# A change to a kernel

A Trainium2 kernel in raw Bass. Each change is traced through the code before it is run; then its result is given, and at the end why.

## The inputs

From the reference program:

~~~python
D_MODEL = 1024
BATCH = 1
SEQ = 1024
DEPTH = 1
D_MIX = D_MODEL
D_CONV = D_MIX // 2
CONV_GROUPS = 8
D_GLA = D_MIX - D_CONV
GLA_HEADS = 4
HEAD_V = D_GLA // GLA_HEADS
HEAD_K = HEAD_V // 2
D_GLA_K = GLA_HEADS * HEAD_K
GATE_RANK = 16
GATE_NORMALIZER = 16.0
CHUNK = 64
D_FF = 2816
CONV_WIDTH = 3
EPS = 1e-6
SPLIT_SIZES = (D_CONV, D_CONV, D_CONV,
               D_GLA_K, D_GLA_K, D_GLA, D_GLA,
               GATE_RANK, GATE_RANK)
D_IN = sum(SPLIT_SIZES)
N_MIXERS = 2
RMS_EPS = 1e-6
MLA_HEADS = 8
QK_NOPE_DIM = 128
QK_ROPE_DIM = 64
V_HEAD_DIM = 128
Q_LORA_RANK = 384
KV_LORA_RANK = 256
ROPE_THETA = 10000.0
Q_BLOCK = 128
MLA_WIDTH = MLA_HEADS * V_HEAD_DIM
MLA_QK_DIM = QK_NOPE_DIM + QK_ROPE_DIM
MLA_IN_WIDTH = Q_LORA_RANK + KV_LORA_RANK + QK_ROPE_DIM + MLA_WIDTH
HYENA_WIDTH = D_MODEL
HYENA_ORDER = 2
SHORT_CONV = 3
POS_EMB_DIM = 33
POS_BANDS = (POS_EMB_DIM - 1) // 2
FILTER_HIDDEN = 64
N_DIRS = 2
DECAY_TARGET = 1e-2
FAST_DECAY_PCT = 0.3
def setup_inputs(seed=0):
    out = dict(first_inputs(seed))
    for name, value in second_inputs(seed + 1).items():
        if name != "x":
            out[name + "_2"] = value
    return out
def setup_inputs(seed=0):
    import zlib
    import numpy as np
    out = dict(_drawn_inputs(seed))
    spreads = {}
    factors = {'gate_bias_fwd': 4.613,
     'gate_bias_bwd': 4.299,
     'l0_norm_2': 8.0,
     'l0_q_norm_2': 8.0,
     'l0_kv_norm_2': 8.0,
     'final_norm_2': 5.9}
    for name, (base, spread) in spreads.items():
        noise = np.random.default_rng([zlib.crc32(name.encode()), seed]).standard_normal(out[name].shape)
        drawn = base * np.exp(spread * noise) if base else spread * noise
        out[name] = jnp.asarray(drawn.astype(out[name].dtype))
    for name, factor in factors.items():
        out[name] = (out[name] * factor).astype(out[name].dtype)
    return out
~~~

## The kernel

This version passes the check below. Parts that the changes do not touch are left out, as marked.

~~~python
from contextlib import ExitStack
import concourse.bass as bass
from concourse import mybir
ACT = mybir.ActivationFunctionType
ALU = mybir.AluOpType
AX = mybir.AxisListType
F32 = mybir.dt.float32
F32R = mybir.dt.float32r
U8 = mybir.dt.uint8
P = 128
T = 1024
HT = 512
D = 1024
KT = D // P
TT = T // P
FF = 2816
FT = FF // P
HEADS = 4
CH = 64
NCH = T // CH
DMA = 16
# ... lines 22 to 26 left out
CT = QT + KVT
SOFT = (P + ROPE) ** -0.5
RING = 3
STG = 2
U_CONV = 13
U_OUT = 25
U_FF = 33
U_LOOP = U_FF + 4
# ... lines 35 to 37 left out
NU = 133
C_PRE, C_POST, C_FPRE, C_FPOST, C_L0, C_FIN = (KT * n for n in range(6))
C_CN = 6 * KT
C_HN = C_CN + CT
# ... lines 42 to 45 left out
NC = C_LOW + 1
def block_kernel(nc, xT, w_units, cols, w_gate, cos_t, sin_t, ident_t, mask_t, outT):
    ctx = ExitStack()
    with ctx:
        def sem(name):
            return ctx.enter_context(nc.semaphore(name))
# ... lines 52 to 56 left out
        mix = nc.dram_tensor("mix", (12 * P, T), F32, kind="Internal").ap()
# ... lines 58 to 61 left out
        col = sb("col", [P, NC])
        idn = sb("idn", [P, P])
# ... lines 64 to 69 left out
        rstd = sb("rstd", [P, T])
        root = sb("root", [P, T])
        sq = sb("sq", [P, 2, T])
        stat = sb("stat", [P, 4, 4])
        xin, = over(("xin", [P, KT, T], F32))
        spill, sgo, gc, gb, conv, prod = over(
            ("spill", [P, 3, T], F32), ("sgo", [P, T], F32), ("gc", [P, T], F32), ("gb", [P, T], F32),
            ("conv", [P, T], F32), ("prod", [P, T + 2], F32))
        qd, kd, vt, _s, scf, scb, ty, qk1 = over(
# ... lines 79 to 86 left out
        ybh, ybl, qk0, ko, kot, vv, spv1 = over(
            ("ybh", [P, 4, T], F32R), ("ybl", [P, 4, T], F32R), ("qk0", [P, 2, T], F32), ("ko", [P, T], F32),
            ("kot", [P, T], F32), ("vv", [P, 2, T], F32), ("spv1", [P, NCH, P], F32))
        pth, ptl, vh, vl, pp = over(
            ("pth", [P, TT, HT], F32R), ("ptl", [P, TT, HT], F32R), ("vh", [P, TT, 2 * P], F32R),
            ("vl", [P, TT, 2 * P], F32R), ("pp", [P, 4, T], F32))
        y3, res = over(("y3", [P, KT, T], F32), ("res", [P, KT, T], F32))
        sb("region2", [P, 16 * T])
        yah, yal, cum, m01, lr, wg = over(
            ("yah", [P, 4, T], F32R), ("yal", [P, 4, T], F32R), ("cum", [P, HEADS, T], F32),
            ("m01", [P, T], F32), ("lr", [32, T], F32), ("wg", [32, HEADS, P], F32))
        _y, _z, spv0, sc0, dec = over(
            ("pad3", [P, 8, T], F32), ("pad4", [P, HEADS, T], F32), ("spv0", [P, NCH, P], F32),
            ("sc0", [P, T], F32), ("dec", [P, 2, NCH], F32))
        _w, xr = over(("pad5", [P, 12, T], F32), ("xr", [P, 2, T], F32))
        ah, al, cc, uu = over(("ah", [P, 4, T], F32R), ("al", [P, 4, T], F32R), ("cc", [P, 2, T], F32),
                              ("uu", [P, 2, T + 2], F32))
        kph, kpl, cost, sint, cl, cq, acc = over(
            ("kph", [P, T], F32R), ("kpl", [P, T], F32R), ("cost", [P, T], F32), ("sint", [P, T], F32),
            ("cl", [P, CT, T], F32R), ("cq", [P, CT, T], F32), ("acc", [P, T], F32))
        _a, _b, knh, knl, rope, qhi = over(
            ("pad6", [P, 4, T], F32), ("pad7", [P, CT, T], F32), ("knh", [P, 2, T], F32R),
# ... lines 109 to 114 stand in the diff
            return psum[:, 2 * n:2 * n + 2, :].rearrange("p a b -> p (a b)")
        def head_parts(k):
            if k < CT:
                return ch[:, k, :], cl[:, k, :]
            if k < CT + 2:
                return knh[:, k - CT, :], knl[:, k - CT, :]
            return kph[:, :], kpl[:, :]
        def chunk_kv(c):
            q = c // 2
            return bank(4 + 2 * (c % 2) + q // 4)[:, q % 4 * P:q % 4 * P + P]
        w_loaded = [sem(f"w_loaded{i}") for i in range(STG)]
        w_high, w_split = sem("w_high"), sem("w_split")
        unit_done = sem("unit_done")
        col_in, const_in, x_in = sem("col_in"), sem("const_in"), [sem(f"x_in{k}") for k in range(KT)]
        ones_set, m01_set, pad_set = sem("ones_set"), sem("m01_set"), sem("pad_set")
        mask_set = sem("mask_set")
        h_hi, h_lo, sq_ready, sq_used = sem("h_hi"), sem("h_lo"), sem("sq_ready"), sem("sq_used")
        root_ready, rstd_ready, evac = sem("root_ready"), sem("rstd_ready"), sem("evac")
        go_silu, spilled = sem("go_silu"), [sem(f"spilled{j}") for j in range(3)]
        gate_done, gate_fn, la_ready, cum_ready = sem("gate_done"), sem("gate_fn"), sem("la_ready"), sem("cum_ready")
# ... lines 135 to 141 stand in the diff
        sc_ready, o_done, osq_ready, osum_done = sem("sc_ready"), sem("o_done"), sem("osq_ready"), sem("osum_done")
        oroot, o_norm, yb_hi, yb_lo = sem("oroot"), sem("o_norm"), sem("yb_hi"), sem("yb_lo")
        acc_step, half_sum, half_root, half_rstd = sem("acc_step"), sem("half_sum"), sem("half_root"), sem("half_rstd")
        half_tile = sem("half_tile")
        xr_in, res_scaled, res_ready, res_out = [sem("xr_in0"), sem("xr_in1")], sem("res_scaled"), sem("res_ready"), sem("res_out")
        yo_zero, up_evac, tap_sum = sem("yo_zero"), sem("up_evac"), sem("tap_sum")
        act_silu, a_mul, a_hi, a_lo = sem("act_silu"), sem("a_mul"), sem("a_hi"), sem("a_lo")
        down_done, down_evac = sem("down_done"), sem("down_evac")
        rope_in, rope_part, kp_sum, kp_hi, kp_lo = sem("rope_in"), sem("rope_part"), sem("kp_sum"), sem("kp_hi"), sem("kp_lo")
        csq_ready, cacc_step, csum_done, c_root, c_rstd = sem("csq_ready"), sem("cacc_step"), sem("csum_done"), sem("c_root"), sem("c_rstd")
        c_norm, c_hi, c_lo = sem("c_norm"), sem("c_hi"), sem("c_lo")
        gate_silu, gate_out = sem("gate_silu"), [sem(f"gate_out{j}") for j in range(3)]
        piece_done, piece_hi, piece_out = sem("piece_done"), sem("piece_hi"), sem("piece_out")
        qp_part, qp_sum, qp_hi, qp_lo = sem("qp_part"), sem("qp_sum"), sem("qp_hi"), sem("qp_lo")
        s_done, s_max, s_bias, s_exp = sem("s_done"), sem("s_max"), sem("s_bias"), sem("s_exp")
        s_inv, p_ready, t_done, pt_hi, pt_lo = sem("s_inv"), sem("p_ready"), sem("t_done"), sem("pt_hi"), sem("pt_lo")
        pv_done, og_ready = sem("pv_done"), sem("og_ready")
        gate_in, head_out = [sem(f"gate_in{g}") for g in range(2)], [sem(f"head_out{g}") for g in range(2)]
        o_in, oh_ready, ol_ready = [sem("o_in0"), sem("o_in1")], sem("oh_ready"), sem("ol_ready")
        res_in, half_done, y_scaled = [sem(f"res_in{m}") for m in range(KT)], sem("half_done"), sem("y_scaled")
        fin_half, out_half = sem("fin_half"), sem("out_half")
        fsq_ready, facc_step, fin_ready, out_done = sem("fsq_ready"), sem("facc_step"), sem("fin_ready"), sem("out_done")
        block = ctx.enter_context(nc.Block())
        def wait(eng, s, v):
            if not isinstance(v, int) or v > 0:
                eng.wait_ge(s, v)
        PIECES = (
# ... lines 169 to 171 left out
        AHEAD = ("K0", "K1", "N0", "R0")
        PAIR = len(PIECES[0]) + len(PIECES[1])
        def pieces(pair, par, step, place, last):
            base, found = pair * PAIR + (len(AHEAD) + len(PIECES[0]) * par), []
            for j, (at, where, kind, bk) in enumerate(PIECES[par]):
                if (at, where) == (step, place) and not (last and par and kind in AHEAD):
                    before = max((k + 1 for k in range(j) if PIECES[par][k][3] == bk), default=bk - 7)
                    found.append((base + j, kind, bk, base + before))
            return found
        def out_of_6(pair, par, step):
            last = max(j for j, p in enumerate(PIECES[par]) if p[0] <= step and p[3] == 6)
            return pair * PAIR + (len(AHEAD) + len(PIECES[0]) * par) + last + 1
        @block.sync
        def _(sync):
            def load(u, s, reuse):
                if reuse is not None:
                    sync.wait_ge(w_split, reuse)
# ... lines 189 to 198 stand in the diff
                sync.wait_ge(fin_half, k + 1)
                sync.dma_start(outT[k, :, 0:HT], y3[:, k, 0:HT]).then_inc(out_half, DMA)
            sync.wait_ge(out_half, KT * DMA)
        @block.gpsimd
        def _(pool):
            pool.memset(ones[:, :], 1.0)
            pool.memset(epsc[:, :], EPS).then_inc(ones_set, 1)
            pool.memset(m01[:, :], 1.0).then_inc(m01_set, 1)
            pool.wait_ge(m01_set, 1)
            chunks = m01[:, :].rearrange("p (n c) -> p n c", c=CH)
            pool.memset(chunks[0:CH, :, 0:1], 0.0).then_inc(m01_set, 1)
            pool.wait_ge(m01_set, 2)
            pool.memset(chunks[CH:P, :, CH - 1:CH], 0.0).then_inc(m01_set, 1)
            pool.wait_ge(m01_set, 3)
            def split(u, s, slot_, loaded, used):
                pool.wait_ge(w_loaded[s], loaded)
                if used is not None:
                    pool.wait_ge(unit_done, used)
                pool.tensor_tensor(wh[:, slot_], wstage[:, s], ones[:, :].unsqueeze(1).to_broadcast([P, 8, P]),
                                   ALU.mult).then_inc(w_high, 1)
# ... lines 219 to 233 stand in the diff
                pool.tensor_tensor(y3[:, k, 0:HT], y3[:, k, 0:HT], rstd[:, 0:HT], ALU.mult).then_inc(fin_half, 1)
        @block.tensor
        def _(pe):
            SPLIT = ((wh, 0), (wh, 1), (wl, 0))
            def products(out, wslot, b, x, xk, start, stop):
                for n, (w, part) in enumerate(SPLIT):
                    for half in range(2):
                        t = slice(half * HT, half * HT + HT)
                        mm = pe.matmul(out[:, t], w[:, wslot, b, :], x[part][:, xk, t],
                                       start=start and n == 0, stop=stop and n == 2)
                return mm
            def unit(out, wslot, x):
                for k in range(KT):
                    mm = products(out, wslot, k, x, k, k == 0, k == KT - 1)
                mm.then_inc(unit_done, 1)
            def first_units(wslots, n):
                for k in range(KT):
                    pe.wait_ge(h_lo, n * KT + k + 1)
                    for j, wslot in enumerate(wslots):
                        mm = products(slot(j), wslot, k, (hh, hl), k, k == 0, k == KT - 1)
                        if k == KT - 1:
                            mm.then_inc(unit_done, 1)
                    pe.wait_ge(sq_ready, n * KT + k + 1)
                    sums(slot(3), sq[:, k % 2, :], k == 0, k == KT - 1).then_inc(sq_used, 1)
# ... lines 258 to 267 left out
            pe.wait_ge(w_split, 1)
            first_units((0,), 0)
            def spilled_units(i):
                for j in range(3):
                    pe.wait_ge(w_split, i * 3 + (j + 2))
                    if isinstance(i, int):
                        if j == 2:
                            pe.wait_ge(evac, 1)
                    else:
                        pe.wait_ge(evac, i * 3 + (j - 1))
                    unit(slot((1 + j) % 3), (1 + j) % 3, H)
            spilled_units(0)
            with pe.Fori(1, 4) as i:
                spilled_units(i)
            pe.wait_ge(const_in, 3 * DMA)
            for g in range(HEADS):
                pe.wait_ge(evac, 11 + g)
                for half in range(2):
                    t = slice(half * HT, half * HT + HT)
                    mm = pe.matmul(slot((13 + g) % 3)[:, t], wg[:, g, :], lr[:, t], start=True, stop=True)
                mm.then_inc(gate_done, 1)
            with pe.Fori(0, 4) as j:
                for r in range(3):
# ... lines 291 to 330 stand in the diff
                pe.wait_ge(state_step, 30 * (h + 1))
                if h:
                    pe.wait_ge(oroot, h)
                for n in range(TT):
                    tok = slice(n * P, (n + 1) * P)
                    pe.matmul(slot(0)[:, tok], vv[:, h % 2, tok], sc[:, tok], start=n % 4 == 0, stop=False,
                              skip_group_check=True)
                    for c in (2 * n, 2 * n + 1):
                        tok = slice(c * CH, (c + 1) * CH)
# ... lines 340 to 369 stand in the diff
                t = slice(half * HT, half * HT + HT)
                for k, (x, xk) in enumerate(Y):
                    if half and k == KT // 2:
                        pe.wait_ge(acc_step, KT)
                        sum_half(0, 6)
                    for n, (w, part) in enumerate(SPLIT):
                        mm = pe.matmul(bank(4 + half), w[:, (U_FF - 1) % RING, k, :], x[part][:, xk, t],
                                       start=k == 0 and n == 0, stop=k == KT - 1 and n == 2)
                mm.then_inc(unit_done if half else half_done, 1)
            pe.wait_ge(acc_step, KT + 1)
            sum_half(1, 7)
            pe.wait_ge(w_split, U_FF + 2)
            pe.wait_ge(evac, 37)
            pe.wait_ge(half_root, 2)
            first_units((U_FF % RING, (U_FF + 1) % RING), 1)
            for j in range(2, 4):
                pe.wait_ge(w_split, U_FF + j + 1)
                if j == 3:
                    pe.wait_ge(root_ready, 2)
                unit(slot(j), (U_FF + j) % RING, H)
            def down(base, buf, groups, wslot=(U_LOOP + 4) % RING):
                pe.wait_ge(w_split, base + 2)
                pe.wait_ge(a_lo, groups * 2 + 2)
                for m in range(KT):
                    if not isinstance(groups, int) or groups or m >= 2:
# ... lines 395 to 400 left out
                    else:
                        mm.then_inc(unit_done, 2)
            def ff_group(i, d, first):
                base = i * 12 + (U_LOOP + 6 * d)
                for j in range(4):
                    pe.wait_ge(w_split, base + (j + 1))
# ... lines 407 to 414 left out
            pe.wait_ge(w_split, U_L0)
# ... lines 416 to 470 left out
            def piece(number, kind, bk, out_before, pair, par):
# ... lines 472 to 484 left out
                else:
                    for n in range(2):
                        tok = slice((2 * half + n) * P, (2 * half + n + 1) * P)
# ... lines 488 to 525 left out
            def head_pair(pair, first, last):
                for par in range(2):
                    for n in range(8):
                        scores(pair, par, n)
                        before = (pair, 0) if par else (pair - 1, 1)
# ... lines 531 to 596 left out
        def _(act):
            act.dma_start(col[:, :], cols).then_inc(col_in, DMA)
# ... lines 599 to 601 left out
            act.dma_start(idn[:, :], ident_t).then_inc(const_in, DMA)
            act.dma_start(rstd[:, 0:2 * P], mask_t).then_inc(const_in, DMA)
            def high_and_square(src, gain, n, k):
                act.activation(hh[:, k, :], src, ACT.Copy, scale=col[:, gain + k:gain + k + 1]).then_inc(h_hi, 1)
                if n * KT + k >= 2:
                    act.wait_ge(sq_used, n * KT + k - 1)
                act.activation(sq[:, k % 2, :], src, ACT.Square).then_inc(sq_ready, 1)
            def take_root(out, src, count, done, signal):
                act.activation(out, src, ACT.Sqrt, bias=epsc[:, :], scale=1.0 / count).then_inc(signal, 1)
            def half_roots(half, n, count):
                act.wait_ge(half_sum, count)
                take_root(root[:, half * HT:half * HT + HT], bank(n), D, None, half_root)
# ... lines 614 to 619 left out
            take_root(root[:, :], slot(3), D, None, root_ready)
            def spills(i):
                for j in range(3):
                    act.wait_ge(evac, i * 3 + (j + 2))
# ... lines 624 to 626 left out
                    act.dma_start(mix[bass.ds(i * (3 * P) + j * P, P), :], spill[:, j, :]).then_inc(spilled[j], DMA)
            with act.Fori(0, 4) as i:
                spills(i)
            act.wait_ge(rstd_ready, 1)
            for g in range(HEADS):
                z = sq[:, g % 2, :]
                act.wait_ge(evac, 14 + g)
                if g:
                    act.wait_ge(la_ready, g)
                act.activation(root[:, :], z, ACT.Abs).then_inc(gate_fn, 1)
                act.wait_ge(gate_fn, 3 * g + 1)
# ... lines 638 to 712 stand in the diff
                act.wait_ge(unit_done, m + (U_OUT + 1))
                act.activation(yo[:, m, :], slot((b + 1) % 3), ACT.Copy)
                if not isinstance(m, int) or m >= 2:
                    act.wait_ge(acc_step, m - 1)
                act.activation(sq[:, b % 2, :], slot((b + 1) % 3), ACT.Square).then_inc(evac, 1)
            act.wait_ge(yb_lo, HEADS)
            for m in range(KT - 1):
                out_tile(m, m)
            for half in range(2):
                t = slice(half * HT, half * HT + HT)
                act.wait_ge(*((unit_done, U_FF) if half else (half_done, 1)))
                act.activation(yo[:, KT - 1, t], bank(4 + half), ACT.Copy)
                if half == 0:
                    act.wait_ge(acc_step, KT - 2)
                act.activation(sq[:, 1, t], bank(4 + half), ACT.Square).then_inc(evac if half else half_tile, 1)
# ... lines 728 to 738 left out
            def ff_pair(p, b):
# ... lines 740 to 742 left out
                act.activation(ah[:, b, :], cc[:, 1, :], ACT.Copy).then_inc(a_hi, 1)
            ff_pair(0, 0)
            ff_pair(1, 1)
            def ff_group(i, d, first):
                for j in range(2):
                    if not first:
                        act.wait_ge(unit_done, i * 12 + (U_LOOP + 6 * d - 6 + 0))
# ... lines 750 to 814 left out
            def normalise(pair, par, n):
                c = pair * 16 + (8 * par + n)
                act.wait_ge(s_inv, c + 1)
                act.activation(pp[:, n % 4, :], pp[:, n % 4, :], ACT.Copy,
                               scale=stat[:, n % 4, 3:4]).then_inc(p_ready, 1)
# ... lines 820 to 848 left out
            def head_pair(pair, first, last):
                for par in range(2):
                    before = (pair, 0) if par else (pair - 1, 1)
# ... lines 852 to 904 left out
            for m in range(KT - 1):
# ... lines 906 to 909 left out
                act.activation(y3[:, m, :], y3[:, m, :], ACT.Copy,
                               scale=col[:, C_FIN + m:C_FIN + m + 1]).then_inc(y_scaled, 1)
            for half in range(2):
# ... lines 913 to 916 left out
                act.activation(y3[:, KT - 1, t], y3[:, KT - 1, t], ACT.Copy,
                               scale=col[:, C_FIN + KT - 1:C_FIN + KT]).then_inc(y_scaled, 1)
# ... lines 919 to 924 left out
        def _(dve):
# ... lines 926 to 952 left out
            def spills(i):
                for j in range(3):
                    dve.wait_ge(unit_done, i * 3 + (j + 2))
# ... lines 956 to 962 left out
            for g in range(HEADS):
                z = sq[:, g % 2, :]
                dve.wait_ge(gate_done, g + 1)
                dve.tensor_scalar(z, slot((13 + g) % 3), col[:, C_BIAS + g:C_BIAS + g + 1], None,
                                  ALU.add).then_inc(evac, 1)
                dve.wait_ge(gate_fn, 3 * g + 3)
                dve.scalar_tensor_tensor(z, z, 0.0, root[:, :], ALU.min, ALU.subtract).then_inc(la_ready, 1)
                dve.wait_ge(la_ready, g + 1)
                dve.tensor_tensor_scan(cum[0:CH, g, :], m01[0:CH, :], z[0:CH, :], 0.0, ALU.mult,
                                       ALU.add).then_inc(cum_ready, 1)
                dve.tensor_tensor_scan(cum[CH:P, g, ::-1], m01[CH:P, ::-1], z[CH:P, ::-1], 0.0, ALU.mult,
                                       ALU.add).then_inc(cum_ready, 1)
            dve.wait_ge(pad_set, 1)
            with dve.Fori(0, 4) as j:
                tap = lambda n: col[:, bass.ds(j * 3 + (C_CA + n), 1)]
                dve.wait_ge(unit_done, j * 3 + (U_CONV + 1))
                scaled(gc[:, :], slot(2), evac)
                dve.wait_ge(unit_done, j * 3 + (U_CONV + 2))
                scaled(prod[:, 1:T + 1], slot(0), evac)
                dve.wait_ge(evac, j * 3 + 19)
                dve.tensor_tensor(prod[:, 1:T + 1], prod[:, 1:T + 1], gc[:, :], ALU.mult).then_inc(prod_ready, 1)
                dve.wait_ge(prod_ready, j + 1)
                dve.wait_ge(conv_mid, j + 1)
                dve.scalar_tensor_tensor(conv[:, :], prod[:, 0:T], tap(0), conv[:, :], ALU.mult,
                                         ALU.add).then_inc(conv_sum, 1)
                dve.wait_ge(conv_sum, j * 3 + 1)
                dve.scalar_tensor_tensor(conv[:, :], prod[:, 2:T + 2], tap(2), conv[:, :], ALU.mult,
                                         ALU.add).then_inc(conv_sum, 1)
                dve.wait_ge(unit_done, j * 3 + (U_CONV + 3))
                scaled(gb[:, :], slot(1), evac)
                dve.wait_ge(evac, j * 3 + 20)
                dve.wait_ge(conv_sum, j * 3 + 2)
                dve.tensor_tensor(conv[:, :], conv[:, :], gb[:, :], ALU.mult).then_inc(conv_sum, 1)
                dve.wait_ge(ya_hi, j + 1)
                dve.tensor_tensor(yal[:, j, :], conv[:, :], f32(yah[:, j, :]), ALU.subtract).then_inc(ya_lo, 1)
            dve.memset(scf[:, :], 0.0)
            dve.memset(scb[:, :], 0.0)
            dve.wait_ge(unit_done, U_OUT)
            for spv in (spv0, spv1):
                dve.memset(spv[0:CH, 0, :], 0.0)
# ... lines 1003 to 1026 stand in the diff
                if h or s:
                    dve.wait_ge(sc_ready, 2 * h + s)
                dve.copy_predicated(scf[:, :], mask[:, 0, :], bank(2))
                dve.copy_predicated(scb[:, :], mask[:, 1, :], bank(3)).then_inc(sc_masked, 1)
                dve.wait_ge(sc_masked, 2 * h + s + 1)
                dve.tensor_tensor(sc[:, s * HT:(s + 1) * HT], scf[:, :], scb[:, :], ALU.add).then_inc(sc_ready, 1)
            def states(h):
                spv = (spv0, spv1)[h % 2]
                dve.wait_ge(kv_done, h + 1)
                if h >= 2:
                    dve.wait_ge(o_done, h - 1)
                for n in range(NCH - 1):
                    for way, rows, c, to in ((0, slice(0, CH), n, n + 1),
                                             (1, slice(CH, P), NCH - 1 - n, NCH - 2 - n)):
                        if n:
                            dve.wait_ge(state_step, 30 * h + 2 * (n - 1) + way + 1)
                        dve.scalar_tensor_tensor(spv[rows, to, :], spv[rows, c, :],
# ... lines 1044 to 1074 stand in the diff
                    dve.tensor_copy(out, src).then_inc(signal, 1)
                else:
                    dve.wait_ge(signal, count)
                    dve.tensor_tensor(out, out, src, ALU.add).then_inc(signal, 1)
            for m in range(KT - 1):
                dve.wait_ge(evac, 30 + m)
                add_squares(root[:, :], sq[:, m % 2, :], m, acc_step, m)
            dve.wait_ge(acc_step, KT - 1)
            for half in range(2):
                t = slice(half * HT, half * HT + HT)
                dve.wait_ge(*((evac, 37) if half else (half_tile, 1)))
                dve.tensor_tensor(root[:, t], root[:, t], sq[:, 1, t], ALU.add).then_inc(acc_step, 1)
                half_inverse(half, 1 + half)
            def residual(n, post, gain):
                for k in range(KT + 1):
                    if k < KT:
                        c = (n - 1) * KT + k
                        dve.scalar_tensor_tensor(yo[:, k, :], yo[:, k, :], col[:, post + k:post + k + 1],
                                                 rstd[:, :], ALU.mult, ALU.mult).then_inc(res_scaled, 1)
# ... lines 1094 to 1108 left out
            def ff_pair(p, b, base, between, first=0):
                tap = lambda s, n: col[:, bass.ds(p * 6 + (C_CF + 3 * s + n), 1)]
                for s in range(2):
                    dve.wait_ge(unit_done, base + (s + 1))
                    scaled(uu[:, s, 1:T + 1], slot(first + s), up_evac)
                    dve.wait_ge(up_evac, p * 2 + (s + 1))
                    dve.tensor_scalar(cc[:, s, :], uu[:, s, 1:T + 1], tap(s, 1), None, ALU.mult).then_inc(tap_sum, 1)
# ... lines 1116 to 1135 left out
            def ff_group(i, d):
                base = i * 12 + (U_LOOP + 6 * d)
# ... lines 1138 to 1265 left out
            def head_pair(pair, first, last):
                for par in range(2):
                    before = (pair, 0) if par else (pair - 1, 1)
# ... lines 1269 to 1389 left out
    same = i[:, None] // CH == i[None, :] // CH
# ... lines 1391 to 1415 left out
~~~

## The check

Each version is built for the chip and then run in the instruction-level simulator with its race detector on. The run must end, and the outputs must be finite and agree with the reference within bounds. A version can fail by a data race, a semaphore race, a deadlock, NaN or inf, wrong values, a read of memory that it has not written, or a refusal by the build. The simulator fills memory that was never written with NaN and refuses most reads of bytes that still belong to an earlier tile.

## Change 1, to the kernel above

~~~diff
--- before.py
+++ after.py
@@ -109,6 +109,7 @@
             ("knl", [P, 2, T], F32R), ("rope", [P, 2, HT], F32), ("qhi", [P, HT], F32R))
         sb("region3", [P, 15 * T + 8])
         psum = ctx.enter_context(nc.psum_tensor("psum", [P, 8, HT], F32))
+        tys = (ty, rstd)
         def bank(n):
             return psum[:, n, :]
         def slot(n):
@@ -135,7 +136,8 @@
         prod_ready, conv_mid, conv_sum = sem("prod_ready"), sem("conv_mid"), sem("conv_sum")
         ya_hi, ya_lo = sem("ya_hi"), sem("ya_lo")
         q_in, k_in, v_in, g_in = sem("q_in"), sem("k_in"), sem("v_in"), sem("g_in")
-        exp_qk, to_last, exp_last, prep_done = sem("exp_qk"), sem("to_last"), sem("exp_last"), sem("prep_done")
+        exp_q, exp_k, to_last, exp_last = sem("exp_q"), sem("exp_k"), sem("to_last"), sem("exp_last")
+        qi_ready, ki_ready, to_first = sem("qi_ready"), sem("ki_ready"), sem("to_first")
         kout_ready = sem("kout_ready")
         kt_done, vt_done, kot_ready, vv_ready = sem("kt_done"), sem("vt_done"), sem("kot_ready"), sem("vv_ready")
         kv_done, state_step, sc_done, sc_masked = sem("kv_done"), sem("state_step"), sem("sc_done"), sem("sc_masked")
@@ -189,10 +191,33 @@
                 sync.dma_start(wstage[:, s], w_units[u]).then_inc(w_loaded[s], DMA)
             for u in range(STG):
                 load(u, u, None)
-            main = (NU - STG) // STG
-            with sync.Fori(0, main) as i:
+            def pairs_of_loads(i):
                 for j in range(STG):
                     load(i * STG + STG + j, j, i * STG + 1 + j)
+            before, main = (U_OUT + RING) // STG, (NU - STG) // STG
+            with sync.Fori(0, before) as i:
+                pairs_of_loads(i)
+            def load_k(h):
+                sync.wait_ge(kout_ready, h)
+                sync.wait_ge(ki_ready, h)
+                for way in range(2):
+                    r = (2 + h // 2) * 3 * P + h % 2 * CH
+                    sync.dma_start(kd[CH * way:CH * way + CH, :], mix[r:r + CH, :]).then_inc(k_in, DMA)
+            def load_q(h):
+                sync.wait_ge(qi_ready, h)
+                for way in range(2):
+                    r = h // 2 * 3 * P + h % 2 * CH
+                    sync.dma_start(qd[CH * way:CH * way + CH, :], mix[r:r + CH, :]).then_inc(q_in, DMA)
+            for h in range(1, HEADS):
+                load_k(h)
+                sync.wait_ge(vt_done, h)
+                sync.dma_start(vt[:, :], mix[(3 * h + 1) * P:(3 * h + 2) * P, :]).then_inc(v_in, DMA)
+                load_q(h)
+            for h in range(1, HEADS):
+                sync.wait_ge(o_norm, 3 * h)
+                sync.dma_start(sgo[:, :], mix[(3 * h + 2) * P:(3 * h + 3) * P, :]).then_inc(g_in, DMA)
+            with sync.Fori(before, main) as i:
+                pairs_of_loads(i)
             for u in range(STG + main * STG, NU):
                 load(u, u % STG, u - STG + 1)
             for k in range(KT):
@@ -219,15 +244,44 @@
                 pool.wait_ge(w_high, u + 1)
                 pool.tensor_tensor(wl[:, slot_], wstage[:, s], wh[:, slot_].bitcast(F32),
                                    ALU.subtract).then_inc(w_split, 1)
-            for u in range(6):
+            def split_one(u):
                 split(u, u % STG, u % RING, DMA * (u // STG + 1), u - RING + 1 if u >= RING else None)
-            main = NU // 6
-            with pool.Fori(1, main) as i:
+            def split_six(i):
                 for j in range(6):
                     split(i * 6 + j, j % STG, j % RING, i * (3 * DMA) + DMA * (j // STG + 1),
                           i * 6 + (j - RING + 1))
-            for u in range(6 * main, NU):
-                split(u, u % STG, u % RING, DMA * (u // STG + 1), u - RING + 1)
+            for u in range(6):
+                split_one(u)
+            with pool.Fori(1, U_OUT // 6) as i:
+                split_six(i)
+            for u in range(U_OUT // 6 * 6, U_OUT + RING):
+                split_one(u)
+            for h in range(1, HEADS):
+                c3 = cum[:, h, :].rearrange("p (n c) -> p n c", c=CH)
+                ko3 = ko[:, :].rearrange("p (n c) -> p n c", c=CH)
+                pool.wait_ge(cum_ready, 2 * h + 2)
+                pool.wait_ge(kt_done, h)
+                pool.wait_ge(*((w_split, U_OUT + RING) if h == 1 else (ki_ready, h)))
+                for rows, last, signal in ((slice(0, CH), CH - 1, to_first), (slice(CH, P), 0, to_last)):
+                    pool.tensor_tensor(ko3[rows], c3[rows, :, last:last + 1].to_broadcast([CH, NCH, CH]),
+                                       c3[rows], ALU.subtract).then_inc(signal, 1)
+                    pool.wait_ge(to_first, h)
+                pool.wait_ge(k_in, 2 * DMA * (h + 1))
+                pool.wait_ge(exp_last, h + 1)
+                pool.tensor_tensor(ko[:, :], kd[:, :], ko[:, :], ALU.mult).then_inc(kout_ready, 1)
+                ki = (qk0, qk1)[h % 2][:, 1, :]
+                pool.wait_ge(exp_k, h + 1)
+                pool.tensor_tensor(ki, kd[:, :], ki, ALU.mult).then_inc(ki_ready, 1)
+            for h in range(HEADS):
+                pool.wait_ge(yb_hi, h + 1)
+                pool.tensor_tensor(ybl[:, h, :], tys[h % 2][:, :], ybh[:, h, :].bitcast(F32),
+                                   ALU.subtract).then_inc(yb_lo, 1)
+            for u in range(U_OUT + RING, (U_OUT // 6 + 1) * 6):
+                split_one(u)
+            with pool.Fori(U_OUT // 6 + 1, NU // 6) as i:
+                split_six(i)
+            for u in range(NU // 6 * 6, NU):
+                split_one(u)
             pool.wait_ge(half_rstd, 5)
             for k in range(KT):
                 pool.wait_ge(y_scaled, k + 1)
@@ -291,40 +345,39 @@
                     pe.wait_ge(w_split, j * 3 + (U_CONV + r + 1))
                     pe.wait_ge(evac, j * 3 + (15 + r))
                     unit(slot((17 + r) % 3), (U_CONV + r) % RING, H)
-            def gla_scores(h):
-                qi, ki = ((qk0, qk1)[h % 2][:, n, :] for n in range(2))
+            def gla_turn(h):
                 pe.wait_ge(kout_ready, h + 1)
                 if h:
-                    pe.wait_ge(sc_masked, 2 * h)
+                    pe.wait_ge(state_step, 30 * h)
                 else:
                     pe.wait_ge(evac, 29)
                 for n in range(TT):
-                    mm = pe.transpose(slot(1)[:, n * P:(n + 1) * P], ko[:, n * P:(n + 1) * P], idn[:, :])
+                    mm = pe.transpose(slot(2)[:, n * P:(n + 1) * P], ko[:, n * P:(n + 1) * P], idn[:, :])
                 mm.then_inc(kt_done, 1)
                 pe.wait_ge(v_in, DMA * (h + 1))
+                for n in range(TT):
+                    mm = pe.transpose(slot(3)[:, n * P:(n + 1) * P], vt[:, n * P:(n + 1) * P], idn[:, :])
+                mm.then_inc(vt_done, 1)
+            def gla_sums(h):
                 pe.wait_ge(kot_ready, h + 1)
-                for n in range(TT):
-                    mm = pe.transpose(slot(1)[:, n * P:(n + 1) * P], vt[:, n * P:(n + 1) * P], idn[:, :])
-                mm.then_inc(vt_done, 1)
                 pe.wait_ge(vv_ready, h + 1)
-                if h:
-                    pe.wait_ge(state_step, 30 * h)
                 for c in range(NCH):
                     rows = slice(CH * (c % 2), CH * (c % 2) + CH)
                     mm = pe.matmul(chunk_kv(c)[:, :], kot[rows, c // 2 * P:c // 2 * P + P],
                                    vv[rows, h % 2, c // 2 * P:c // 2 * P + P], start=True, stop=True)
                 mm.then_inc(kv_done, 1)
-                pe.wait_ge(prep_done, h + 1)
-                for s in range(2):
-                    if s:
-                        pe.wait_ge(sc_masked, 2 * h + 1)
-                    for n in range(4):
-                        tok = slice((4 * s + n) * P, (4 * s + n + 1) * P)
-                        for way in range(2):
-                            rows = slice(CH * way, CH * way + CH)
-                            mm = pe.matmul(bank(2 + way)[:, n * P:(n + 1) * P], ki[rows, tok], qi[rows, tok],
-                                           start=True, stop=True)
-                    mm.then_inc(sc_done, 1)
+            def gla_scores(h, s):
+                qi, ki = ((qk0, qk1)[h % 2][:, n, :] for n in range(2))
+                pe.wait_ge(qi_ready, h + 1)
+                pe.wait_ge(ki_ready, h + 1)
+                wait(pe, sc_masked, 2 * h + s)
+                for n in range(4):
+                    tok = slice((4 * s + n) * P, (4 * s + n + 1) * P)
+                    for way in range(2):
+                        rows = slice(CH * way, CH * way + CH)
+                        mm = pe.matmul(bank(2 + way)[:, n * P:(n + 1) * P], ki[rows, tok], qi[rows, tok],
+                                       start=True, stop=True)
+                mm.then_inc(sc_done, 1)
             def gla_output(h):
                 qi, sc, spv = (qk0, qk1)[h % 2][:, 0, :], (sc0, sq[:, 1, :])[h % 2], (spv0, spv1)[h % 2]
                 pe.wait_ge(sc_ready, 2 * h + 2)
@@ -340,30 +393,45 @@
                         mm = pe.matmul(slot(0)[:, tok], spv[:, c, :], qi[:, tok], start=False,
                                        stop=c % 8 == 7, skip_group_check=True)
                 mm.then_inc(o_done, 1)
+            def gla_norm(h):
                 pe.wait_ge(osq_ready, h + 1)
                 sums(slot(0), sq[:, 0, :]).then_inc(osum_done, 1)
-            gla_scores(0)
-            for h in range(HEADS):
-                if h + 1 < HEADS:
-                    gla_scores(h + 1)
-                gla_output(h)
             Y = [((yah, yal), k) for k in range(4)] + [((ybh, ybl), k) for k in range(4)]
-            def out_unit(m, wslot, pslot):
+            def out_unit(m, ks=range(KT)):
                 pe.wait_ge(w_split, m + (U_OUT + 1))
-                if not isinstance(m, int):
-                    pe.wait_ge(evac, m + 27)
-                for k, (x, xk) in enumerate(Y):
-                    if isinstance(m, int) and m == 0:
-                        if k == 0:
-                            pe.wait_ge(ya_lo, 4)
-                        if k >= 4:
-                            pe.wait_ge(yb_lo, k - 3)
-                    mm = products(slot(pslot), wslot, k, x, xk, k == 0, k == KT - 1)
-                mm.then_inc(unit_done, 1)
-            out_unit(0, U_OUT % RING, 1)
-            with pe.Fori(0, 2) as i:
-                for r in range(3):
-                    out_unit(i * 3 + (1 + r), (U_OUT + 1 + r) % RING, (2 + r) % 3)
+                pe.wait_ge(evac, m + 27)
+                for k in ks:
+                    x, xk = Y[k]
+                    if m < 2 and k >= 4:
+                        pe.wait_ge(yb_lo, k - 3)
+                    mm = products(slot((m + 1) % 3), (U_OUT + m) % RING, k, x, xk, k == 0, k == KT - 1)
+                if ks[-1] == KT - 1:
+                    mm.then_inc(unit_done, 1)
+            for h in range(2):
+                gla_turn(h)
+                gla_sums(h)
+                gla_scores(h, 0)
+                gla_scores(h, 1)
+            gla_output(0)
+            for h in range(HEADS - 2):
+                gla_turn(h + 2)
+                gla_sums(h + 2)
+                gla_scores(h + 2, 0)
+                gla_norm(h)
+                gla_scores(h + 2, 1)
+                gla_output(h + 1)
+            pe.wait_ge(ya_lo, 4)
+            pe.wait_ge(sc_masked, 2 * HEADS)
+            out_unit(0, range(4))
+            gla_norm(HEADS - 2)
+            gla_output(HEADS - 1)
+            out_unit(1, range(4))
+            gla_norm(HEADS - 1)
+            for ks in (range(4, KT - 1), [KT - 1]):
+                for m in range(2):
+                    out_unit(m, ks)
+            for m in range(2, KT - 1):
+                out_unit(m)
             pe.wait_ge(w_split, U_FF)
             pe.wait_ge(evac, 27 + KT - 1)
             for half in range(2):
@@ -638,75 +706,69 @@
                 act.activation(root[:, :], root[:, :], ACT.Exp, scale=-1.0).then_inc(gate_fn, 1)
                 act.wait_ge(gate_fn, 3 * g + 2)
                 act.activation(root[:, :], root[:, :], ACT.Ln, bias=1.0).then_inc(gate_fn, 1)
-            def load_qk(h):
-                for way in range(2):
-                    rows = slice(CH * way, CH * way + CH)
-                    for dst, base, s in ((qd, 0, q_in), (kd, 2, k_in)):
-                        r = (base + h // 2) * 3 * P + h % 2 * CH
-                        act.dma_start(dst[rows, :], mix[r:r + CH, :]).then_inc(s, DMA)
-            def load_v(h):
-                act.dma_start(vt[:, :], mix[(3 * h + 1) * P:(3 * h + 2) * P, :]).then_inc(v_in, DMA)
-            def load_go(h):
-                act.dma_start(sgo[:, :], mix[(3 * h + 2) * P:(3 * h + 3) * P, :]).then_inc(g_in, DMA)
             for s in spilled:
                 act.wait_ge(s, 4 * DMA)
-            load_qk(0)
-            load_v(0)
-            load_go(0)
+            for way in range(2):
+                rows = slice(CH * way, CH * way + CH)
+                act.dma_start(kd[rows, :], mix[6 * P:6 * P + CH, :]).then_inc(k_in, DMA)
+                act.dma_start(qd[rows, :], mix[0:CH, :]).then_inc(q_in, DMA)
+            act.dma_start(vt[:, :], mix[P:2 * P, :]).then_inc(v_in, DMA)
+            act.dma_start(sgo[:, :], mix[2 * P:3 * P, :]).then_inc(g_in, DMA)
             with act.Fori(0, 4) as j:
                 act.wait_ge(prod_ready, j + 1)
                 act.activation(conv[:, :], prod[:, 1:T + 1], ACT.Copy,
                                scale=col[:, bass.ds(j * 3 + (C_CA + 1), 1)]).then_inc(conv_mid, 1)
                 act.wait_ge(conv_sum, j * 3 + 3)
                 act.activation(yah[:, j, :], conv[:, :], ACT.Copy).then_inc(ya_hi, 1)
-            def decay_k(h):
+            def decay_last(h):
                 act.wait_ge(cum_ready, 2 * h + 2)
+                if h >= 2:
+                    act.wait_ge(state_step, 30 * (h - 1))
                 last = cum[:, h, :].rearrange("p (n c) -> p n c", c=CH)
                 act.activation(dec[0:CH, h % 2, :], last[0:CH, :, CH - 1], ACT.Exp, scale=1 / 16)
                 act.activation(dec[CH:P, h % 2, :], last[CH:P, :, 0], ACT.Exp, scale=1 / 16)
                 act.wait_ge(to_last, h + 1)
                 act.activation(ko[:, :], ko[:, :], ACT.Exp, scale=1 / 16).then_inc(exp_last, 1)
+            def decay_k(h):
+                act.wait_ge(*((sc_done, 2 * (h - 1)) if h >= 2 else (unit_done, U_OUT)))
+                act.activation((qk0, qk1)[h % 2][:, 1, :], cum[:, h, :], ACT.Exp, scale=-1 / 16).then_inc(exp_k, 1)
             def decay_q(h):
-                e1, e2 = ((qk0, qk1)[h % 2][:, n, :] for n in range(2))
-                if h < 2:
-                    act.wait_ge(unit_done, U_OUT)
-                act.activation(e1, cum[:, h, :], ACT.Exp, scale=1 / 16)
-                act.activation(e2, cum[:, h, :], ACT.Exp, scale=-1 / 16).then_inc(exp_qk, 1)
+                act.wait_ge(*((o_done, h - 1) if h >= 2 else (unit_done, U_OUT)))
+                act.activation((qk0, qk1)[h % 2][:, 0, :], cum[:, h, :], ACT.Exp, scale=1 / 16).then_inc(exp_q, 1)
             def turned_kv(h):
                 act.wait_ge(kt_done, h + 1)
                 if h:
                     act.wait_ge(kv_done, h)
-                act.activation(kot[:, :], slot(1), ACT.Copy).then_inc(kot_ready, 1)
-                if h + 1 < HEADS:
-                    act.wait_ge(prep_done, h + 1)
-                    load_qk(h + 1)
+                act.activation(kot[:, :], slot(2), ACT.Copy).then_inc(kot_ready, 1)
                 act.wait_ge(vt_done, h + 1)
-                act.activation(vv[:, h % 2, :], slot(1), ACT.Copy).then_inc(vv_ready, 1)
-                if h + 1 < HEADS:
-                    load_v(h + 1)
-            decay_k(0)
-            decay_q(0)
-            turned_kv(0)
-            decay_k(1)
-            decay_q(1)
+                act.activation(vv[:, h % 2, :], slot(3), ACT.Copy).then_inc(vv_ready, 1)
+            def output_high(h):
+                act.wait_ge(o_norm, 3 * h + 3)
+                act.activation(ybh[:, h, :], tys[h % 2][:, :], ACT.Copy).then_inc(yb_hi, 1)
+            for h in range(2):
+                decay_last(h)
+                decay_k(h)
+                decay_q(h)
+                turned_kv(h)
+            decay_last(2)
+            decay_k(2)
             for h in range(HEADS):
-                if h + 1 < HEADS:
-                    turned_kv(h + 1)
-                if h + 2 < HEADS:
-                    decay_k(h + 2)
-                act.wait_ge(o_done, h + 1)
-                if h:
-                    act.wait_ge(yb_lo, h)
-                act.activation(ty[:, :], slot(0), ACT.Copy)
-                act.activation(sq[:, 0, :], slot(0), ACT.Square).then_inc(osq_ready, 1)
                 if h + 2 < HEADS:
                     decay_q(h + 2)
+                    turned_kv(h + 2)
+                act.wait_ge(o_done, h + 1)
+                if h >= 2:
+                    act.wait_ge(yb_lo, h - 1)
+                act.activation(tys[h % 2][:, :], slot(0), ACT.Copy)
+                act.activation(sq[:, 0, :], slot(0), ACT.Square).then_inc(osq_ready, 1)
+                if h:
+                    output_high(h - 1)
                 act.wait_ge(osum_done, h + 1)
                 take_root(root[:, :], slot(0), P, None, oroot)
-                act.wait_ge(o_norm, 3 * h + 3)
-                act.activation(ybh[:, h, :], ty[:, :], ACT.Copy).then_inc(yb_hi, 1)
-                if h + 1 < HEADS:
-                    load_go(h + 1)
+                if h + 3 < HEADS:
+                    decay_last(h + 3)
+                    decay_k(h + 3)
+            output_high(HEADS - 1)
             for k in range(2):
                 act.dma_start(xr[:, k, :], xT[k]).then_inc(xr_in[k], DMA)
             def out_tile(m, b):
@@ -1003,24 +1065,23 @@
                 ins = dve.memset(spv[CH:P, NCH - 1, :], 0.0)
             ins.then_inc(pad_set, 1)
             dve.wait_ge(pad_set, 2)
-            def prepare_k(h):
-                c3 = cum[:, h, :].rearrange("p (n c) -> p n c", c=CH)
+            def queries(h):
+                qi = (qk0, qk1)[h % 2][:, 0, :]
+                dve.wait_ge(q_in, 2 * DMA * (h + 1))
+                dve.wait_ge(exp_q, h + 1)
+                dve.scalar_tensor_tensor(qi, qd[:, :], CH ** -0.5, qi, ALU.mult, ALU.mult).then_inc(qi_ready, 1)
+            def first_keys():
+                c3 = cum[:, 0, :].rearrange("p (n c) -> p n c", c=CH)
                 ko3 = ko[:, :].rearrange("p (n c) -> p n c", c=CH)
-                if h:
-                    dve.wait_ge(kt_done, h)
                 for rows, last in ((slice(0, CH), CH - 1), (slice(CH, P), 0)):
                     ins = dve.tensor_tensor(ko3[rows], c3[rows, :, last:last + 1].to_broadcast([CH, NCH, CH]),
                                             c3[rows], ALU.subtract)
                 ins.then_inc(to_last, 1)
-                dve.wait_ge(k_in, 2 * DMA * (h + 1))
-                dve.wait_ge(exp_last, h + 1)
+                dve.wait_ge(k_in, 2 * DMA)
+                dve.wait_ge(exp_last, 1)
                 dve.tensor_tensor(ko[:, :], kd[:, :], ko[:, :], ALU.mult).then_inc(kout_ready, 1)
-            def prepare_q(h):
-                qi, ki = ((qk0, qk1)[h % 2][:, n, :] for n in range(2))
-                dve.wait_ge(q_in, 2 * DMA * (h + 1))
-                dve.wait_ge(exp_qk, h + 1)
-                dve.scalar_tensor_tensor(qi, qd[:, :], CH ** -0.5, qi, ALU.mult, ALU.mult)
-                dve.tensor_tensor(ki, kd[:, :], ki, ALU.mult).then_inc(prep_done, 1)
+                dve.wait_ge(exp_k, 1)
+                dve.tensor_tensor(qk0[:, 1, :], kd[:, :], qk0[:, 1, :], ALU.mult).then_inc(ki_ready, 1)
             def masked(h, s):
                 sc = (sc0, sq[:, 1, :])[h % 2]
                 dve.wait_ge(sc_done, 2 * h + s + 1)
@@ -1044,31 +1105,26 @@
                                                  dec[rows, h % 2, c:c + 1], chunk_kv(c)[rows, :], ALU.mult,
                                                  ALU.add).then_inc(state_step, 1)
             def head_norm(h):
+                out = tys[h % 2][:, :]
                 dve.wait_ge(oroot, h + 1)
-                dve.reciprocal(rstd[:, :], root[:, :]).then_inc(o_norm, 1)
+                dve.reciprocal(root[:, :], root[:, :]).then_inc(o_norm, 1)
                 dve.wait_ge(o_norm, 3 * h + 1)
-                dve.tensor_tensor(ty[:, :], ty[:, :], rstd[:, :], ALU.mult).then_inc(o_norm, 1)
+                dve.tensor_tensor(out, out, root[:, :], ALU.mult).then_inc(o_norm, 1)
                 dve.wait_ge(o_norm, 3 * h + 2)
                 dve.wait_ge(g_in, DMA * (h + 1))
-                dve.scalar_tensor_tensor(ty[:, :], ty[:, :], col[:, C_HN:C_HN + 1], sgo[:, :], ALU.mult,
+                dve.scalar_tensor_tensor(out, out, col[:, C_HN:C_HN + 1], sgo[:, :], ALU.mult,
                                          ALU.mult).then_inc(o_norm, 1)
-                dve.wait_ge(yb_hi, h + 1)
-                dve.tensor_tensor(ybl[:, h, :], ty[:, :], f32(ybh[:, h, :]), ALU.subtract).then_inc(yb_lo, 1)
-            prepare_k(0)
-            prepare_q(0)
-            prepare_k(1)
-            masked(0, 0)
-            states(0)
-            masked(0, 1)
-            prepare_q(1)
+            def head_scores(h):
+                queries(h)
+                masked(h, 0)
+                states(h)
+                masked(h, 1)
+            first_keys()
+            head_scores(0)
+            head_scores(1)
             for h in range(HEADS):
-                if h + 1 < HEADS:
-                    masked(h + 1, 0)
-                    states(h + 1)
-                    masked(h + 1, 1)
                 if h + 2 < HEADS:
-                    prepare_k(h + 2)
-                    prepare_q(h + 2)
+                    head_scores(h + 2)
                 head_norm(h)
             def add_squares(out, src, m, signal, count):
                 if m == 0:
~~~

### Trace

**Step 1. Hunks in order.**
- `tys = (ty, rstd)`: `rstd` becomes the output buffer of odd heads.
- Semaphores: `exp_qk`, `prep_done` go; `exp_q`, `exp_k`, `qi_ready`, `ki_ready`, `to_first` come.
- Sync: the load loop is cut at `before`; loads of `kd`, `vt`, `qd`, `sgo` for heads 1 to 3 sit in the cut.
- Pool: splits are cut at unit 28; `ko`, `ki` (heads 1 to 3) and `ybl` are computed in the cut.
- PE: transposes move to `slot(2)`, `slot(3)`; scores split by `s`; `gla_norm` separates; out units 0 and 1 are split by `k`.
- ACT: only head 0 loads remain; decays split; new order.
- DVE: `queries`, `first_keys`; `head_norm` inverts `root` in place; `ybl` leaves.

**Step 2. Weight ring.** `before` = 28 // 2 = 14, so sync loads units 2 to 29; unit 29 waits `w_split` 28. Pool splits 0 to 27 before the cut; split 27 waits `unit_done` 25, the last conv unit. After the cut come 28, 29, then `Fori(5, 22)` for 30 to 131, then 132: all 133 units. Split 28 waits `unit_done` 26, which needs `yb_lo` 4, raised by Pool just before. Out units 0, 1, 2 need `w_split` 26, 27, 28, all raised before the cut. No cycle forms.

**Step 3. Sync loads.** Rows: `load_k(h)` gives `(2 + h // 2) * 3 * P + h % 2 * CH`, which at h = 0 is ACT's `6 * P`. Can a load overwrite a buffer in use? `kd` has two readers, closed by `kout_ready` h and `ki_ready` h; `qd` by `qi_ready` h; `vt` by `vt_done` h; `sgo` by `o_norm` 3h. Each signal follows a wait on the previous load's full count (`k_in` 32h and so on), so no two heads' DMAs share a count. The spills into `mix` are ordered through ACT's `spilled` waits, its head 0 loads, then `kout_ready` 1. The `sgo` loads come after `load_q(3)`, which needs `qi_ready` 3 from `head_scores(2)`; that precedes `head_norm(1)`, the first waiter on `g_in` 32.

**Step 4. Pool on `ko` and `ki`.** The skill warns that consecutive Pool instructions are no barrier between its cores. For h = 1: waits `cum_ready` 4, `kt_done` 1 (PE finished with `ko`), `w_split` 28. The first half raises `to_first`, Pool waits on it, the second raises `to_last` to 2, so `to_last` covers both halves. ACT's `exp_last` 2 and `k_in` 64 gate the multiply; `exp_k` 2 gates `ki`. For h = 2, 3 the wait on `ki_ready` h drains the previous head. `to_last`, `kout_ready`, `ki_ready` each take a DVE increment, then Pool's: Pool's come after `kt_done` 1 and `k_in` 64, and sync issued that load after both DVE signals. All operands are SBUF, as GPSIMD requires. The declarations of `wl` and `ybh`'s region are partly left out; `ybl` is `F32R`, written as `wl` is from an `F32` bitcast.

**Step 5. Banks 4 to 7.** `slot(2)` is banks 4, 5, `slot(3)` banks 6, 7, and `chunk_kv` covers 4 to 7. Could a transpose hit `states`? `gla_turn(h)` waits `state_step` 30h, the end of `states(h-1)`; h = 0 waits `evac` 29 (1 + 12 + 4 + 12, the last conv evacuation), which also follows the root taken from `slot(3)` through `rstd`. `gla_sums` waits `kot_ready` and `vv_ready`, so ACT has left both slots; `states(h)` waits `kv_done`. `kot` is rewritten after `kv_done` h. `out_unit(1, range(4))` writes `slot(2)` after `gla_output(3)` waited `state_step` 120.

**Step 6. Banks 0 to 3.** `gla_scores(h, s)` waits `sc_masked` 2h + s: none, 1, 2, up to 7; the first is covered by `evac` 29. `out_unit(0, range(4))` enters `slot(1)` after `sc_masked` 8. Its group stays open while `gla_norm` and `gla_output` start groups in banks 0, 1; the Trainium skill, "PSUM — Partial Sum Buffer", states that a first matmul clears bits only in its own bank, so the partial sums survive. `out_unit(2)` writes `slot(0)` with only `evac` 29; is `take_root` of head 3 done? PE waited `yb_lo` 4 at k = 7, which follows `yb_hi` 4, `o_norm` 12, `oroot` 4. Unit 3 waits `evac` 30, tile 0's evacuation of `slot(1)`. `unit_done` 26 and 27 arrive in order m = 0, 1.

**Step 7. Two-deep buffers.** `dec` for h = 2, 3 waits `state_step` 30, 60. `ki` waits `sc_done` 2, 4. `qi` waits `o_done` 1, 2, and that same ACT wait precedes the `vv[:, h % 2]` copy whose reader is `gla_output(h-2)`. `sc` of head h is written after `queries(h)` waited `exp_q`, hence after `o_done` h − 1; `spv` keeps its own wait.

**Step 8. `tys` and `root`.** `rstd` is first overwritten at h = 1, long after `evac` 29 closed the `scaled` reads; the mask staged in it is consumed in lines left out, before the first inverse lands there. Heads 2, 3 wait `yb_lo` 1, 2 before the copy. DVE reads `tys` after `oroot`, later on ACT's FIFO queue than the copy. Does `take_root(h)` clobber `root` under DVE's multiply of head h − 1? `output_high(h - 1)` waits `o_norm` 3h just before it. Later writes of `rstd` and `root` follow `evac` 30, which ACT raises after `yb_lo` 4, Pool's last read of `rstd` as `tys`. The `xr` loads overlay `spv0` at 12T and are issued after `o_norm` 12.

**Step 9. Progress.** Heads 0, 1 run in step on all engines. `gla_output(0)` needs `sc_ready` 2, `state_step` 30. `gla_turn(2)` needs `exp_last` 3, which ACT gives before waiting `o_done` 1. `gla_norm(0)` gets `osq_ready` 1 after `turned_kv(2)`; `oroot` 1 releases `gla_output(1)` and `head_norm(0)`. `decay_last(3)` needs `to_last` 4, from `kt_done` 3 and `ki_ready` 3, both earlier. `decay_q(3)` needs `o_done` 2; `queries(3)` then releases `gla_scores(3, 0)`; `oroot` 2 needs `o_norm` 3 and `osum_done` 2. `osq_ready` 3, 4 need `yb_lo` 1, 2, from `yb_hi` raised one trip earlier. `oroot` 3 needs `o_norm` 6 and so `g_in` 32, issued after `o_norm` 3. Every wait is met.

**Step 10. Forecast.** No fault was found: arithmetic is unchanged, no space is added, and only three more semaphores are taken. The riskiest new access is `out_unit(2)` into `slot(0)`, closed by `pe.wait_ge(yb_lo, k - 3)`; next is `take_root` into `root`, closed by `act.wait_ge(o_norm, 3 * h + 3)`. The version should pass.

Verdict before the run: it passes the check (chance of passing: 85 in 100).

### Result

The version passed the check.

## Why change 1 passed

A near version failed with a data race:

~~~text
RaceCondition: Serialization hazard (Pool instruction with Q7 core 4 reading SBUF partitions 64-79 then Pool instruction with Q7 core 0 reading SBUF partitions 64-79): the earlier instruction is Pool instruction #66 and engine Pool is only synchronized with Pool instructions through #65 when the current instruction issues; two Q7 cores both reading, or both writing, the same 16 SBUF partitions at the same time can corrupt data and hang the Pool engine (seen on trn2 hardware). Make the Pool engine wait for the earlier instruction's completion before it issues the current one.
Earlier instruction:
[cut]
~~~

From that version to this one:

~~~diff
--- before.py
+++ after.py
@@ -138,5 +138,5 @@
         q_in, k_in, v_in, g_in = sem("q_in"), sem("k_in"), sem("v_in"), sem("g_in")
         exp_q, exp_k, to_last, exp_last = sem("exp_q"), sem("exp_k"), sem("to_last"), sem("exp_last")
-        qi_ready, ki_ready = sem("qi_ready"), sem("ki_ready")
+        qi_ready, ki_ready, to_first = sem("qi_ready"), sem("ki_ready"), sem("to_first")
         kout_ready = sem("kout_ready")
         kt_done, vt_done, kot_ready, vv_ready = sem("kt_done"), sem("vt_done"), sem("kot_ready"), sem("vv_ready")
@@ -262,8 +262,9 @@
                 pool.wait_ge(cum_ready, 2 * h + 2)
                 pool.wait_ge(kt_done, h)
-                for rows, last in ((slice(0, CH), CH - 1), (slice(CH, P), 0)):
-                    ins = pool.tensor_tensor(ko3[rows], c3[rows, :, last:last + 1].to_broadcast([CH, NCH, CH]),
-                                             c3[rows], ALU.subtract)
-                ins.then_inc(to_last, 1)
+                pool.wait_ge(*((w_split, U_OUT + RING) if h == 1 else (ki_ready, h)))
+                for rows, last, signal in ((slice(0, CH), CH - 1, to_first), (slice(CH, P), 0, to_last)):
+                    pool.tensor_tensor(ko3[rows], c3[rows, :, last:last + 1].to_broadcast([CH, NCH, CH]),
+                                       c3[rows], ALU.subtract).then_inc(signal, 1)
+                    pool.wait_ge(to_first, h)
                 pool.wait_ge(k_in, 2 * DMA * (h + 1))
                 pool.wait_ge(exp_last, h + 1)
~~~

The weak place was Pool's subtraction on `slice(CH, P)`. The rule comes from the message: two Q7 cores may not both read, or both write, the same 16 partitions without a completion wait. There core 0 reads partitions 64-79, which fits the 64-partition instruction starting at 64, while an earlier, likely full-width, instruction reads them with core 4.

The pair is cut from the message. The earlier one is likely unit 27's `wl` subtraction. Pool had waited only on `w_high`, and `kt_done` 1 implies only `w_split` 25 (9 + 13 + 2 + 1). For heads 2 and 3 the `ki` multiply stands in that place.

`pool.wait_ge(*((w_split, U_OUT + RING) if h == 1 else (ki_ready, h)))` drains that instruction. `pool.wait_ge(to_first, h)` adds a completion wait between the halves. Either wait alone: not run. Afterwards `exp_last`, which follows `to_last`, holds back the full-width `ko` multiply. In the original kernel these subtractions ran on DVE, outside this rule.

The message has core 0 on 64-79 and forbids read against read. The message says that the hazard was seen on trn2 hardware; no chip run is shown here.

The trace in hindsight. Step 4 decided it: it recalled that consecutive Pool instructions are no barrier, listed `w_split` 28 and `to_first`, and said that `ki_ready` h drains the previous head, but the only reason it gave was that `to_last` covers both halves of `ko`. It did not see that the upper-half instruction meets the preceding full-width one on partitions 64-79 from another core. Step 10 named `slot(0)` and `root` as riskiest, while the near version broke on Pool.

Some steps rested on left-out lines, among them step 4 on `wl`'s type, step 5 on `scaled` reading `rstd`, step 8 on the mask staged in `rstd`. The pass settles these for the build and the simulator only.

To carry over. When an instruction on a partition range that does not start at 0 is moved to Pool, check for a completion wait between it and its Pool neighbours that touch the same partitions, including neighbours that only read or use other buffers.
